# A change to a kernel

A Trainium2 kernel in raw Bass. Each change is traced through the code before it is run; then its result is given, and at the end why.

## The inputs

From the reference program:

~~~python
D_MODEL = 1024
BATCH = 1
SEQ = 256
DEPTH = 1
N_FOX_HEADS = 8
FOX_HEAD_DIM = 64
FOX_WIDTH = N_FOX_HEADS * FOX_HEAD_DIM
N_DIFF_HEADS = 4
DIFF_QK_DIM = 64
DIFF_V_DIM = 2 * DIFF_QK_DIM
DIFF_QK_WIDTH = N_DIFF_HEADS * 2 * DIFF_QK_DIM
DIFF_WIDTH = N_DIFF_HEADS * DIFF_V_DIM
MIX_WIDTH = FOX_WIDTH + DIFF_WIDTH
IN_SIZES = (FOX_WIDTH, FOX_WIDTH, FOX_WIDTH, N_FOX_HEADS,
            DIFF_QK_WIDTH, DIFF_QK_WIDTH, DIFF_WIDTH)
IN_WIDTH = sum(IN_SIZES)
IN_SPLITS = tuple(int(v) for v in np.cumsum(IN_SIZES)[:-1])
ROPE_THETA = 500000.0
ROPE_DIM = DIFF_QK_DIM // 4
D_FF = 2816
FFN_RESIDUAL_WEIGHT = 0.5
Q_BLOCK = 128
RMS_EPS = 1e-6
HG_HEADS = 8
HG_DK = 128
HG_DV = 128
HG_WIDTH = HG_HEADS * HG_DK
HG_CHUNK = 64
AT_HEADS = 8
AT_DH = 128
AT_WIDTH = AT_HEADS * AT_DH
MOBA_BLOCK = 256
MOBA_TOPK = 3
Q_CHUNK = 16
REL_BUCKETS = 32
REL_MAX_DIST = 128
D_FF_2 = -(-8 * D_MODEL // (3 * 256)) * 256
N_BRANCH = 2
NORM_EPS = 1e-6
IN_COLS = sum(IN_SIZES_2)
def setup_inputs(seed=0):
    out = dict(first_inputs(seed))
    for name, value in second_inputs(seed + 1).items():
        if name != "x":
            out[name + "_2"] = value
    return out
def setup_inputs(seed=0):
    import zlib
    import numpy as np
    out = dict(_drawn_inputs(seed))
    spreads = {}
    factors = {'ffn1_post_g': 3.858,
     'mix_post_g': 3.547,
     'fox_forget_b': 8.0,
     'diff_lambda_q1': 8.0,
     'diff_subln_g': 4.626,
     'ffn2_pre_g': 5.476,
     'ffn2_post_g': 7.928,
     'attn_norm_g_2': 5.625,
     'hg_out_norm_g_2': 8.0,
     'q_norm_g_2': 8.0,
     'k_norm_g_2': 8.0,
     'rel_bias_table_2': 5.003,
     'ffn_norm_g_2': 5.363}
    for name, (base, spread) in spreads.items():
        noise = np.random.default_rng([zlib.crc32(name.encode()), seed]).standard_normal(out[name].shape)
        drawn = base * np.exp(spread * noise) if base else spread * noise
        out[name] = __import__('jax').numpy.asarray(drawn.astype(out[name].dtype))
    for name, factor in factors.items():
        out[name] = (out[name] * factor).astype(out[name].dtype)
    return out
~~~

## The kernel

This version passes the check below. Parts that the changes do not touch are left out, as marked.

~~~python
from contextlib import ExitStack
import numpy as np
import concourse.bass as bass
from concourse import mybir
F32 = mybir.dt.float32
F32R = mybir.dt.float32r
BF16 = mybir.dt.bfloat16
U8 = mybir.dt.uint8
ALU = mybir.AluOpType
ACT = mybir.ActivationFunctionType
AX = mybir.AxisListType.X
P = 128
S = 256
TT = S // P
D = 1024
KT = D // P
D_FF = 2816
FC = 256
NC = D_FF // FC
BLK = 512
RING = 3
PIECE = 2048
# ... lines 23 to 25 left out
REL_BUCKETS, REL_MAX_DIST = 32, 128
# ... lines 27 to 31 left out
TOEP = 384
AUG = 64 + 2
FQ, FK, FV, DQ, DK, DV, MIX = (512 * n for n in range(7))
# ... lines 35 to 48 left out
T_FFN1, T_WIN, T_WOUT, T_FFN2, T_WIN2, T_WHG, T_WAT, T_WOUT2, T_FFN3 = range(9)
# ... lines 50 to 52 left out
FILLS = [DIFF_FIRST if u == T_WOUT else BY_HALF if u in (T_FFN1, T_WOUT2) else BY_TILE for u in range(9)]
C_ID, C_TRI, C_ONES, C_MASK, C_COS, C_SIN, C_SAME = 0, 128, 256, 384, 512, 528, 544
C_END = 608
# ... lines 56 to 71 left out
G_TURN, G_QG, G_KG, G_GAM, G_END = 0, 72, 73, 74, 90
def constants():
    c = np.zeros((P, C_END), np.float32)
    row, col = np.arange(P)[:, None], np.arange(P)[None, :]
    c[:, C_ID:C_ID + P] = row == col
    c[:, C_TRI:C_TRI + P] = row <= col
    c[:, C_ONES:C_ONES + P] = 1.0
    c[:, C_MASK:C_MASK + P] = np.where(col > row, MASKED, 0.0)
    inv = np.float32(ROPE_THETA) ** (-np.arange(0, 16, 2, dtype=np.float32) / np.float32(16))
    ang = np.arange(S, dtype=np.float32)[:, None] * inv[None, :].astype(np.float32)
    for t in range(TT):
        c[:, C_COS + 8 * t:C_COS + 8 * t + 8] = np.cos(ang[t * P:(t + 1) * P])
        c[:, C_SIN + 8 * t:C_SIN + 8 * t + 8] = np.sin(ang[t * P:(t + 1) * P])
    c[:, C_SAME:C_SAME + HALF] = row % HALF == np.arange(HALF)[None, :]
    lv = np.zeros((P, N_RADIX, QN), np.float32)
    for r, m in enumerate(RADIX):
        for i, (at, n) in enumerate(((QX, 3 * m), (QY, 2 * m), (QZ, m))):
            of_block = (np.arange(n * HALF // (4 * m)) // n)[None, :]
            lv[:, r, at:at + of_block.size] = (row % HALF // (4 * m) == of_block) & (row // m % 4 == i)
    dist = 255 - np.arange(S)
    exact = REL_BUCKETS // 2
    nf = np.maximum(dist, 1).astype(np.float32)
    large = exact + (np.log(nf / exact) / np.log(REL_MAX_DIST / exact) * (REL_BUCKETS - exact)).astype(np.int32)
    bucket = np.where(dist < exact, dist, np.minimum(large, REL_BUCKETS - 1))
    hot = (np.arange(REL_BUCKETS)[:, None] == bucket[None, :]).astype(np.float32)
    return c, lv, hot
def per(ap, m):
# ... lines 99 to 105 stand in the diff
        def sem(name):
            return ctx.enter_context(nc.semaphore(name))
        level = sb("level", [P, N_RADIX, QN], U8)
        id16 = sb("id16", [P, P], BF16)
        mx = sb("mx", [P, 8])
        nmx = sb("nmx", [P, 8])
        x = sb("x", [P, TT, D])
        raw = sb("raw", [P, RING, PIECE])
        whi = sb("whi", [P, RING, PIECE], F32R)
        wlo = sb("wlo", [P, RING, PIECE], F32R)
        act_in = sb("act_in", [P, KT, 2, S], F32R)
        act_hi, act_lo = act_in[:, :, 0, :], act_in[:, :, 1, :]
        xs = sb("xs", [P, TT, D])
        tmp = sb("tmp", [P, 2, BLK])
        junk = sb("junk", [P, D], BF16)
        post = sb("post", [P, D])
        with nc.sbuf_tensor("proj_rounded", [P, TT, PROJ], F32R) as proj_rounded:
            pass
        proj = sb("proj", [P, TT, PROJ])
        with ExitStack() as ffn_part:
            sil, hid = (ffn_part.enter_context(nc.sbuf_tensor(n, [P, TT, FC], F32)) for n in ("sil", "hid"))
# ... lines 127 to 129 left out
        q_sb = sb("att_q", [P, 2, S])
        k_sb = sb("att_k", [P, 2, S])
        e_sb = sb("att_e", [P, 2, 3 * P])
        pT_sb = sb("att_pT", [P, 2, 3 * P])
        dec_sb = sb("att_dec", [P, 2, 3 * P])
        fixed = sb("fixed", [P, G_END + C_END])
# ... lines 136 to 147 stand in the diff
        lam = sb("lam", [P, 8])
        sums = sb("sums", [P, 62])
        post_ms = sb("post_ms", [P, TT])
        ms = sb("ms", [P, 32])
        rstd = sb("rstd", [P, 60])
        warm = sb("warm", [P, 5])
        den = sb("den", [P, 4])
        rden = sb("rden", [P, 12])
        acc = ctx.enter_context(nc.psum_tensor("acc", [P, TT, 2, BLK], F32))
        gu = ctx.enter_context(nc.psum_tensor("gu", [P, TT, BLK], F32))
        tp = ctx.enter_context(nc.psum_tensor("tp", [P, 2, BLK], F32))
        def block_banks(g):
            b = g - 6
            if b < 6:
                return [gu, acc[:, 0, :, :], acc[:, 1, :, :], acc[:, 0, :, :], tp, acc[:, 0, :, :]][g] if b < 0 else \
                    [gu, acc[:, 0, :, :], acc[:, 1, :, :]][b % 3]
            return [gu, tp][b % 2] if b < 14 else [acc[:, 0, :, :], tp][b % 2]
        def evac_n(g):
            return g + 1 - (4 if g > 7 else 0)
        def head_banks(n):
            return [acc[:, 1, :, :], gu, acc[:, 0, :, :], acc[:, 1, :, :], gu, acc[:, 0, :, :], acc[:, 1, :, :], tp][n]
        def head_places(tile, at, i):
            return tile[:, :, at + i * P:at + (i + 1) * P]
        FORMER = {3: 1, 5: 3, 14: 12, 15: 13, 16: 14, 17: 15, 18: 16, 19: 17, 21: 19, 22: 20, 23: 21}
        def right_of(ap, m):
            return ap.rearrange("p (b two m) -> p b two m", two=2, m=m)[:, :, 1, :]
# ... lines 174 to 180 stand in the diff
        raw_in = [sem(f"raw_in{s}") for s in range(RING)]
        hi_ready, lo_ready, piece_used = sem("hi_ready"), sem("lo_ready"), sem("piece_used")
        row_product, row_copied, row_padded = sem("row_product"), sem("row_copied"), sem("row_padded")
        row_out, rows_spread, bias_in, post_in = sem("row_out"), sem("rows_spread"), sem("bias_in"), sem("post_in")
        dve_setup, act_setup = sem("dve_setup"), sem("act_setup")
        src_ready, turn_full, turn_scaled = sem("src_ready"), sem("turn_full"), sem("turn_scaled")
        act_hi_ready, act_lo_ready = sem("act_hi_ready"), sem("act_lo_ready")
# ... lines 188 to 240 left out
        turned = acc[:, 1, :, :]
        def pair(p):
            return (1, 0, 2)[p // 4], p % 4
        def score_banks(p):
            return tp if p in (4, 6) else gu
# ... lines 246 to 249 left out
        def late_half(p, h):
            return gu[:, h, 0:S] if pair(p)[0] == 1 else late(p)[:, h * S:(h + 1) * S]
        def early_half(p, h):
            return gu[:, h, S:S + P] if pair(p)[0] == 1 else early(p)[:, h * P:(h + 1) * P]
        def late_both(p):
            return gu[:, :, 0:S] if pair(p)[0] == 1 else heads(late(p), 2)
        def early_both(p):
            return gu[:, :, S:S + P] if pair(p)[0] == 1 else heads(early(p), 2)
        def o_place(p, h, t):
            if pair(p)[0] == 0:
                return score_banks(p)[:, 1, S + (2 * h + t) * 64:S + (2 * h + t + 1) * 64]
            if pair(p)[0] == 1:
                return gu[:, 1 - t, 0:P]
            return gu[:, 0, (2 * h + t) * P:(2 * h + t + 1) * P]
        def wout_banks(b):
            return (acc[:, 0, :, :], tp)[b]
        def total(m, t, b):
            return wout_banks(b)[:, t, :] if m == 1 else acc[:, t, b, :]
# ... lines 268 to 292 left out
        def fill_bank(u, i):
            if u == T_WOUT:
                return (gu if i < 2 else acc[:, 1, :, :])[:, i % 2, :]
            return {T_FFN2: acc[:, 1, :, :], T_WHG: acc[:, 1, :, :], T_WOUT2: gu}.get(u, tp)[:, i % 2, :]
# ... lines 297 to 303 stand in the diff
        def first_gain(i, a):
            at = G_TURN + 4 * FILLS[T_FFN1][i][1] + a
            return cols[:, at:at + 1]
        def scaled_n(f):
# ... lines 308 to 312 left out
        X_TURNS = [T_FFN1, T_WIN, T_FFN2, T_WIN2, T_FFN3]
        def last_hT(h, t):
            return h[:, 2 * t:2 * t + 2, P:2 * P]
        gate, row = tmp[:, 0, :].rearrange("p (a n) -> p a n", a=2), tmp[:, 1, 0:S]
        turned_rstd, turned_hid = acc[:, 1, 0, 0:S], acc[:, 1, 1, :].rearrange("p (a n) -> p a n", a=2)
# ... lines 318 to 328 left out
        for name in ("pre0", "post0", "pre1", "diff", "post1", "pre2", "post2", "pre3", "moba_q", "moba_k", "hg",
# ... lines 330 to 332 left out
            elif name in ("moba_q", "moba_k"):
# ... lines 334 to 378 left out
        def _(sp):
            def load(k, r, parts):
                if k >= RING:
                    sp.wait_ge(lo_ready, k - RING + 1 + 3 * r)
                for dst, src in parts:
                    sp.dma_start(dst, src).then_inc(raw_in[k % RING], 16)
            def gate_up(f, k, r, c, j):
                dst = raw[:, k % RING, :].rearrange("p (k n) -> p k n", k=4)
                load(k, r, [(dst[:, :, w * FC:(w + 1) * FC],
                             m.rearrange("(k p) n -> p k n", p=P)[:, 4 * j:4 * j + 4, bass.ds(c * FC, FC)])
                            for w, m in enumerate((wg_d[f], wu_d[f]))])
            def gate_or_up(w, k, r, c):
                dst = raw[:, k % RING, :].rearrange("p (k n) -> p k n", k=KT)
                load(k, r, [(dst[:, 4 * a:4 * a + 4, :],
                             w.rearrange("(k p) n -> p k n", p=P)[:, 4 * a:4 * a + 4, bass.ds(c * FC, FC)])
                            for a in range(2)])
            def down(f, k, r, c):
                dst = raw[:, k % RING, :].rearrange("p (k n) -> p k n", k=2)
                load(k, r, [(dst[:, w, :], wd_d[f][bass.ds(c * FC + w * P, P), :]) for w in range(2)])
            def x_part(t, h):
                sp.dma_start(x[:, t, h * BLK:(h + 1) * BLK], x_d[t * P:(t + 1) * P, h * BLK:(h + 1) * BLK])\
                  .then_inc(x_in[2 * t + h], 16)
            def half_piece(j, a):
                dst = raw[:, j, :].rearrange("p (k n) -> p k n", k=4)
# ... lines 403 to 413 stand in the diff
                x_part(1, 1)
                half_piece(1, 1)
            def ffn(f, n0):
                if f == 0:
# ... lines 418 to 421 left out
                gate_or_up(wg_d[f], n0 + 2, 0, 1)
                if f == 0:
                    sp.dma_start(fixed[:, G_END + P:], fixed_d[:, G_END + P:]).then_inc(fixed_in, 16)
                gate_or_up(wu_d[f], n0 + 3, 0, 1)
                down(f, n0 + 4, 0, 0)
                with sp.Fori(2, NC - 1) as c:
                    gate_or_up(wg_d[f], n0 + 5, c - 2, c)
                    down(f, n0 + 6, c - 2, c - 1)
                    gate_or_up(wu_d[f], n0 + 7, c - 2, c)
# ... lines 431 to 435 left out
            def wide(w, k, r, col, j):
                dst = raw[:, k % RING, :].rearrange("p (k n) -> p k n", k=4)
                src = w.rearrange("(k p) n -> p k n", p=P)
                load(k, r, [(dst[:, 2 * a:2 * a + 2, :], src[:, 4 * j + 2 * a:4 * j + 2 * a + 2, bass.ds(col, BLK)])
# ... lines 440 to 447 left out
            def post_gain(m):
                if m:
                    sp.wait_ge(x_half, 2 * TT * m)
                else:
                    sp.wait_ge(dve_setup, 1)
                sp.dma_start(post[:, :], post_d[m:m + 1, :].to_broadcast([P, D])).then_inc(post_in, 16)
# ... lines 454 to 466 left out
            for n in range(HG_PIECES):
                gate_or_up(win2_d, N_WIN2 + 4 + n, 0, (HF if n < 4 else HQ) // FC + n % 4)
            with sp.Fori(2, 6) as i:
# ... lines 470 to 474 left out
            for t in range(TT):
                for b in range(2):
                    for c in range(2 if t and b else 1):
                        sp.wait_ge(x_half, bank_n(4, t, b) + c)
                        at = slice(b * BLK + c * S, b * BLK + (c + 1) * S) if t and b else slice(b * BLK, (b + 1) * BLK)
                        sp.dma_start(out_d[t * P:(t + 1) * P, at], x[:, t, at]).then_inc(out_in, 16)
            sp.wait_ge(out_in, 16 * (2 * TT + 1))
        @block.tensor
        def _(pe):
# ... lines 484 to 518 left out
            def turn_by_rows(banks, a, src):
                for n in range(2):
                    at = slice(64 * n, 64 * n + 64)
                    mm = pe.transpose(banks[:, n, 64 * a:64 * a + 64], src[at, :], idn[at, at])
                return mm
            def fill(u, i, src):
# ... lines 525 to 528 left out
                for a in range(4):
                    mm = pe.transpose(fill_bank(u, i)[:, a * P:(a + 1) * P], src(t, 4 * h + a), idn)
                mm.then_inc(turn_full, 1)
            def fills(u, src, *which):
                for i in which:
                    fill(u, i, src)
# ... lines 535 to 541 left out
            def warm_up(n):
                for _ in range(n):
                    pe.matmul(gu[:, 1, :], junk[:, 0:P], junk[:, 0:BLK], start=True, stop=True)
            def first_block():
                u = T_FFN1
                def turn(i):
                    t, h = FILLS[u][i]
                    pe.wait_ge(x_in[2 * t + h], 16)
# ... lines 550 to 560 stand in the diff
                    pe.matmul(gu[:, t, :], hi, w_hi, start=j == 0 and a == 0, stop=False)
                    pe.matmul(gu[:, t, :], lo, w_hi, start=False, stop=False)
                    if rests is not None:
                        pe.wait_ge(*rests)
                    return pe.matmul(gu[:, t, :], hi, w_lo, start=False, stop=j == 1 and a == 3)
                pe.wait_ge(warm_ready, 1)
                warm_up(7)
# ... lines 568 to 584 stand in the diff
                pe.wait_ge(part_hi, 3)
                product(0, 0, 2, rests=(part_lo, 3))
                pe.wait_ge(hi_ready, 1)
# ... lines 588 to 593 stand in the diff
                pe.wait_ge(part_hi, 4)
                product(1, 0, 0, rests=(part_lo, 4))
                product(1, 0, 1)
                pe.wait_ge(hi_ready, 2)
                product(1, 0, 2, rests=(lo_ready, 2))
# ... lines 599 to 623 left out
            def ffn(f, n0, u_next):
# ... lines 625 to 631 left out
                def turn_last(t):
                    pe.wait_ge(h_ready, h0 + 2 * NC - 1 + t)
                    for a in range(2):
                        mm = pe.transpose(gu[:, t, a * P:(a + 1) * P], hid[:, t, a * P:(a + 1) * P], idn)
# ... lines 636 to 655 left out
                def down(k, r, hT, first, t, ends=False):
# ... lines 657 to 659 left out
                    for a in range(2):
                        for b in range(2):
                            mm = three(acc[:, t, b, :], *hT(a, t), w_hi[:, a, b * BLK:(b + 1) * BLK],
# ... lines 663 to 666 left out
                def last_down(k, t):
# ... lines 668 to 670 left out
                    for b in range(2):
                        if t and b and u_next is None:
                            for c in range(2):
                                at = slice(b * BLK + c * S, b * BLK + (c + 1) * S)
                                for a in range(2):
                                    mm = three(gu[:, c, 0:S], *of_last(a, t), w_hi[:, a, at], w_lo[:, a, at],
# ... lines 677 to 679 left out
                        for a in range(2):
                            mm = three(acc[:, t, b, :], *of_last(a, t), w_hi[:, a, b * BLK:(b + 1) * BLK],
# ... lines 682 to 709 left out
                half(k + 1, 0, tp, 1, 0).then_inc(gu_first, 1)
# ... lines 711 to 988 left out
            pe.matmul(tp[:, 1, P:S], f[1], tri, start=False, stop=True).then_inc(decay_sum, 1)
# ... lines 990 to 1077 left out
            for b in range(2):
                half(N_WOUT2 + 2 + b, 0, acc[:, :, b, :], 1, 0, T_WOUT2).then_inc(acc_bank, 1)
# ... lines 1080 to 1088 left out
        def _(act):
            def hi(k, r=0):
# ... lines 1091 to 1095 left out
                act.activation(split_weights(k)[0], raw[:, k % RING, :], ACT.Copy).then_inc(hi_ready, 1)
            def fills(u, *which):
                if u in TURN_AFTER:
                    act.wait_ge(piece_used, TURN_AFTER[u])
                for i in which:
                    f = turn_n(u) + i
                    act.wait_ge(turn_scaled, scaled_n(f))
                    act.activation(turned_place(u, *FILLS[u][i])[0], heads(tmp[:, f % 2, :], 4), ACT.Copy)\
                       .then_inc(act_hi_ready, 1)
# ... lines 1105 to 1138 left out
            def ffn(f, n0, n1):
                h0, s0, t0 = 2 * f * NC, 2 * f * (NC - 2), f * (2 * NC - 1)
                def edge_silu(k, c, t):
# ... lines 1142 to 1147 left out
                    act.activation(sil[:, t, :], (tp if c else gu)[:, t, 0:FC], ACT.Silu, scale=rstd[:, t:t + 1])                       .then_inc(sil_ready, 1)
# ... lines 1149 to 1152 left out
                def hidden(c, a):
                    act.wait_ge(h_ready, h0 + 2 * c + 1 + a)
                    act.activation(hT_hi[:, a, :], hid[:, a, :], ACT.Copy).then_inc(hT_hi_ready, 1)
# ... lines 1156 to 1166 left out
                act.activation(row, turned_rstd, ACT.Copy).then_inc(rstd_row, 1)
                act.wait_ge(hT_full, 3 * f + 1)
                act.activation(hT_hi[:, :, :], turned_hid, ACT.Copy).then_inc(hT_hi_ready, 1)
# ... lines 1170 to 1191 left out
                for t in range(TT):
# ... lines 1193 to 1195 left out
                    act.activation(last_hT(act_hi, t), heads(gu[:, t, 0:S], 2), ACT.Copy).then_inc(hT_hi_ready, 1)
            def evac(g, used, dst):
                act.wait_ge(piece_used, used)
                src = block_banks(g)[:, 0, :]
# ... lines 1200 to 1212 left out
            def q_out(p):
                kind, i = pair(p)
                act.wait_ge(qkT_full, p + 1)
                if kind == 1:
                    act.activation(q_sb[:, 0, :], turned[:, 0, 0:S], ACT.Copy, scale=FOX_SCALE).then_inc(qT_ready, 1)
# ... lines 1218 to 1224 left out
            def exps(p):
# ... lines 1226 to 1229 left out
                src = logits(p)
# ... lines 1231 to 1247 left out
            def weights_out(p):
# ... lines 1249 to 1252 left out
                act.activation(pT_sb[:, 0, 0:n], turned[:, 0, 0:n], ACT.Copy).then_inc(pT_a, 1)
            def diff_and_fox():
                def first_out(p):
# ... lines 1256 to 1258 left out
                    act.activation(proj[:, 0, MIX + BLK + p * P:MIX + BLK + (p + 1) * P], o_place(p, 0, 0), ACT.Copy,
                                   scale=rden[:, n + 2:n + 3]).then_inc(o_first, 1)
                def squares(i):
                    act.wait_ge(o_out, i + 1)
                    act.wait_ge(o_first, i + 1)
                    for t in range(TT):
                        src = proj[:, t, MIX + BLK + i * P:MIX + BLK + (i + 1) * P]
                        n = 2 * i + t
                        ins = act.activation(junk[:, n * P:(n + 1) * P], src, ACT.Square, accum_out=sums[:, 2 + n:3 + n])
# ... lines 1268 to 1311 left out
            def rounded_out(p):
                act.wait_ge(pv_done, p + 1)
                act.activation(attn_hi(p - 8), heads(gu[:, 0, :], 2), ACT.Copy).then_inc(attn_hi_ready, 1)
# ... lines 1315 to 1337 left out
                    for h in here[2]:
                        after(n0, g0, h)
                return here[1]
            def load_table(n, function):
# ... lines 1342 to 1364 stand in the diff
                act.dma_start(row_d, proj[0:8, 0, 0:TOEP]).then_inc(row_out, 16)
# ... lines 1366 to 1383 stand in the diff
            first_hi(1, 2, 2)
            fills(T_FFN1, 3)
            hi(2)
            ffn(0, N_FFN1, N_WIN)
            act.wait_ge(row_out, 16)
            act.dma_start(skew_d.rearrange("(p h n) -> p h n", p=P, h=8),
                          row_d.rearrange("(o h) n -> o h n", o=1).to_broadcast([P, 8, TOEP])).then_inc(rows_spread, 16)
# ... lines 1391 to 1419 left out
            act.activation(head_row, tp[:, 0, 0:S], ACT.Copy).then_inc(rstd_row, 1)
# ... lines 1421 to 1439 left out
            def spread(r, t):
# ... lines 1441 to 1445 left out
                for i, at in ((1, QY), (0, QX), (2, QZ)):
                    n = (3 - i) * m
                    place = hg_queries(t)[:, :, at:at + n * HALF // (4 * m)].rearrange("p h (b n) -> p h b n", n=n)
                    ins = act.activation(place[:, :, :, 0:m], q[:, :, :, (i + 1) * m:(i + 2) * m], ACT.Copy)
# ... lines 1450 to 1465 left out
            def unpack(t):
                act.wait_ge(hg_copied, product_n(N_RADIX - 1, t))
                for a in range(2):
                    at = slice(a * HALF, (a + 1) * HALF)
                    ins = act.activation(attnT[at, 2 * t, :, at], heads(packed(t)[at, :], 8), ACT.Copy)
# ... lines 1471 to 1473 left out
            for t in range(TT):
                act.activation(attnT[0:HALF, 2 * t, :, HALF:P], heads(acc[t * HALF:(t + 1) * HALF, 0, 0, :], 8), ACT.Copy)\
# ... lines 1476 to 1485 left out
            act.activation(attnT[:, 1, :, :], heads(acc[:, 0, :, :].rearrange("p b n -> p (b n)"), 8), ACT.Copy)\
# ... lines 1487 to 1491 left out
            for t in range(TT):
                act.wait_ge(hg_o, t + 1)
                act.wait_ge(head_sums, head_n("moba_k", t))
                act.activation(xs[:, t, :], acc[:, t, :, :].rearrange("p b n -> p (b n)"), ACT.Square)\
# ... lines 1496 to 1528 left out
        def _(pool):
# ... lines 1530 to 1554 left out
            def ffn(f):
                h0, s0 = 2 * f * NC, 2 * f * (NC - 2)
                pool.wait_ge(rstd_row, rstd_rows(f))
                with pool.Fori(1, NC - 1) as c:
                    for a in range(2):
                        pool.wait_ge(gate_sum, s0 + 2 * c - 1 + a)
                        pool.tensor_tensor(gate[:, a, :], gate[:, a, :], row, ALU.mult).then_inc(gate_scaled, 1)
                        pool.wait_ge(sil_ready, h0 + 2 * c + 1 + a)
                        pool.tensor_tensor(sil[:, a, :], sil[:, a, :], row, ALU.mult).then_inc(sil_scaled, 1)
            def odd_heads(a, one):
# ... lines 1565 to 1571 stand in the diff
            pool.dma_start(rows[:, :], rows_d.to_broadcast([P, R_END])).then_inc(tail_in, 16)
            pool.dma_start(post[:, 0:N_RADIX * QN], level_d).then_inc(tail_in, 16)
            norm("pre0")
            odd_heads(fox_q, -1.0)
            odd_heads(fox_k, 1.0)
# ... lines 1577 to 1595 left out
            pool.dma_start(bass.AP(tensor=row_d.tensor, offset=0, ap=[[S, 8], [1, S]]), decay_rows).then_inc(aug_out, 16)
            pool.wait_ge(aug_out, 16)
            for a, r in ((fox_q, 0), (fox_k, 1)):
                for h, at in ((0, 64), (1, 0)):
                    pool.dma_start(a[h][at + r:at + r + 1, :, :], bass.AP(tensor=row_d.tensor, offset=h * S, ap=[[8 * S, 1], [2 * S, 4], [1, S]]))                        .then_inc(aug_in, 16)
# ... lines 1601 to 1634 left out
            for t in range(TT):
                pool.dma_start(heads(proj[:, t, HI:HI + D], 8),
                             bass.AP(tensor=skew_d.tensor, offset=P - 1 + t * P,
# ... lines 1638 to 1642 left out
        def _(dve):
# ... lines 1644 to 1648 left out
            def lo(k, r=0):
                dve.wait_ge(hi_ready, k + 1 + 3 * r)
                w_hi, w_lo = split_weights(k)
                dve.tensor_tensor(w_lo, raw[:, k % RING, :], w_hi.bitcast(F32), ALU.subtract).then_inc(lo_ready, 1)
            def half_lo(k, b):
                dve.wait_ge(hi_ready, k + 1)
                w_hi, w_lo = (w[:, b * PIECE // 2:(b + 1) * PIECE // 2] for w in split_weights(k))
                ins = dve.tensor_tensor(w_lo, raw[:, k % RING, b * PIECE // 2:(b + 1) * PIECE // 2], w_hi.bitcast(F32),
# ... lines 1657 to 1659 left out
            def fill_scaled(u, i):
                f = turn_n(u) + i
                dve.wait_ge(turn_full, f + 1)
# ... lines 1663 to 1667 left out
            def fill_rest(u, i):
                f = turn_n(u) + i
                dve.wait_ge(act_hi_ready, f + 1)
                hi, rest = turned_place(u, *FILLS[u][i])
                dve.tensor_tensor(rest, heads(tmp[:, f % 2, :], 4), hi.bitcast(F32), ALU.subtract)\
                   .then_inc(act_lo_ready, 1)
# ... lines 1674 to 1704 left out
            def residual(j, t, b):
                await_bank(dve, j, t, b)
                dve.tensor_tensor(columns(x, t, b), columns(x, t, b), acc[:, t, b, :], ALU.add).then_inc(x_half, 1)
# ... lines 1708 to 1732 left out
            def ffn(f, n0, n1):
# ... lines 1734 to 1742 left out
                def gate_parts(k, r, c, a):
# ... lines 1744 to 1747 left out
                    dve.tensor_reduce(gate[:, a, :], tp[:, a, :].rearrange("p (two n) -> p n two", two=2), AX, ALU.add)                       .then_inc(gate_sum, 1)
                def up_parts(k, r, c, a):
# ... lines 1750 to 1753 left out
                    dve.tensor_reduce(hid[:, a, :], gu[:, a, :].rearrange("p (two n) -> p n two", two=2), AX, ALU.add)                       .then_inc(up_sum, 1)
# ... lines 1755 to 1796 left out
            def evac(g, used, dst):
                dve.wait_ge(piece_used, used)
                src = block_banks(g)[:, 1, :]
# ... lines 1800 to 1828 left out
            def maxima(p, late_found=False):
                dve.wait_ge(scores_done, p + 1)
                lt, el = late_both(p), early_both(p)
                if p >= 8:
                    if p >= 10:
                        dve.wait_ge(exp_done, p - 1)
                    i, dst = p - 8, logits(p)
# ... lines 1836 to 1916 left out
            def diff_and_fox():
# ... lines 1918 to 1966 left out
                fill_rest(T_WOUT, 0)
# ... lines 1968 to 1972 left out
                fill_rest(T_WOUT, 1)
# ... lines 1974 to 2020 left out
            def first_lo(j, a, n):
# ... lines 2022 to 2024 left out
                else:
                    dve.wait_ge(part_hi, a + 1 if j == 0 else 4)
                w_hi, w_lo = split_weights(j)
                dve.tensor_tensor(w_lo[:, cut], raw[:, j, cut], w_hi[:, cut].bitcast(F32), ALU.subtract)\
# ... lines 2029 to 2038 stand in the diff
                    ins.then_inc(act_lo_ready if a == 3 else tile_lo, 1)
            def first_setup():
                dve.wait_ge(tail_in, 16 * 3)
                dve.wait_ge(fixed_in, 16)
# ... lines 2043 to 2045 left out
                dve.wait_ge(act_setup, 1)
                dve.tensor_tensor(fgw_split[:, :, 1, :], fgw[:, :, :], fgw_split[:, :, 0, :].bitcast(F32), ALU.subtract)\
                   .then_inc(dve_setup, 1)
                g = cols[:, G_TURN + 8 * T_WOUT + 4:G_TURN + 8 * T_WOUT + 8]
                link(dve.tensor_scalar(g, g, 1.0 - LAM_INIT, None, ALU.mult))
# ... lines 2051 to 2066 stand in the diff
            lo(2)
            ffn(0, N_FFN1, N_WIN)
            norms_between(0, T_WIN, N_WIN)
            dve.wait_ge(rstd_ready, norm_n("pre1", 1))
            dve.wait_ge(row_out, 16)
# ... lines 2072 to 2074 left out
            dve.tensor_copy(tmp[0:16, 1, 0:S], tp[0:16, 0, 0:S]).then_inc(gate_copied, 1)
# ... lines 2076 to 2087 left out
            for t in range(TT):
                ins = dve.scalar_tensor_tensor(out=lf[:, 2, t, :], in0=tp[:, 0, P * t + 8:P * t + 16],
                                               scalar=rstd[:, t:t + 1], in1=rows[:, R_FB:R_FB + 8], op0=ALU.mult, op1=ALU.add)
            link(ins)
            for t in range(TT):
                ins = dve.scalar_tensor_tensor(out=lf[:, 1, t, :], in0=tp[:, 0, P * t:P * t + 8],
# ... lines 2094 to 2108 left out
            for h in range(4, 11):
                after(N_WIN, 0, h)
                if h == 9:
                    dve.wait_ge(decay_sum, 1)
                    dve.tensor_copy(decay_rows, tp[0:8, 1, 0:S]).then_inc(aug_ready, 1)
# ... lines 2114 to 2125 left out
            def summed(i):
# ... lines 2127 to 2133 left out
                elif i >= 10:
# ... lines 2135 to 2297 left out
            def merge_hg(b):
                dve.wait_ge(piece_used, N_WHG + 2 + 2 * b)
                dve.wait_ge(merge_gates, TT)
                for t in range(TT):
                    total, gate = (proj[:, t, col + b * BLK:col + (b + 1) * BLK] for col in (HI, G0))
                    dve.tensor_tensor(total, acc[:, t, b, :], gate, ALU.mult).then_inc(merged, 1)
            def merge_at(b):
# ... lines 2305 to 2307 left out
                link(dve.tensor_tensor(gate, (gu, tp)[b][:, :, :], gate, ALU.mult))
# ... lines 2309 to 2331 left out
            link(dve.tensor_tensor(last, last, acc[:, 1, 1, :], ALU.add))
            residual(4, 1, 0)
            dve.wait_ge(last_part, 1)
            dve.tensor_tensor(last[:, 0:S], last[:, 0:S], gu[:, 0, 0:S], ALU.add).then_inc(x_half, 1)
            dve.wait_ge(piece_used, N_END)
            dve.tensor_tensor(last[:, S:BLK], last[:, S:BLK], gu[:, 1, 0:S], ALU.add).then_inc(x_half, 1)
def kernel(**inputs):
    import concourse.bacc as bacc
    from concourse.bass_utils import run_bass_kernel_spmd
    def of(name, *shape):
        return np.ascontiguousarray(np.asarray(inputs[name]).reshape(shape))
    const, lv, hot_np = constants()
    one = np.ones((P, 8), np.float32)
    def by_feature(name):
        return of(name, KT, P).T
    def of_head(name, times):
        return np.repeat(of(name, P, 1), times, axis=1)
    packed_cols = np.concatenate([
# ... lines 2350 to 2352 left out
        by_feature("ffn_norm_g_2"), of("q_norm_g_2", P, 1), of("k_norm_g_2", P, 1),
        of("hg_lb_gamma_2", 2, KT, P).transpose(2, 0, 1).reshape(P, 16)], axis=1)
    packed_rows = np.concatenate([
        of(n, 1, 64) for n in ("diff_lambda_q1", "diff_lambda_k1", "diff_lambda_q2", "diff_lambda_k2")
    ] + [of("fox_forget_b", 1, 8)], axis=1)
    arrays = {"x": of("x", S, D)}
    for f, names in enumerate((("ffn1_w_gate", "ffn1_w_up", "ffn1_w_down"),
                               ("ffn2_w_gate", "ffn2_w_up", "ffn2_w_down"),
                               ("w_ffn_gate_2", "w_ffn_up_2", "w_ffn_down_2"))):
        for what, name in zip(("gate", "up"), names):
            arrays[f"{what}{f}"] = of(name, D, D_FF)
        arrays[f"down{f}"] = of(names[2], D_FF, D)
    arrays["w_in"] = of("w_in", D, 3080)
    arrays["w_out"] = of("w_out", D, D)
    arrays["w_in_2"] = of("w_in_2", D, PROJ)
    for name in ("w_branch_hg_2", "w_branch_attn_2", "w_out_2"):
        arrays[name] = of(name, D, D)
# ... lines 2370 to 2378 stand in the diff
    skew = nc.dram_tensor("skew", (P * 8 * TOEP,), F32, kind="Internal").ap()
# ... lines 2380 to 2386 stand in the diff
~~~

## The check

Each version is built for the chip and then run in the instruction-level simulator with its race detector on. The run must end, and the outputs must be finite and agree with the reference within bounds. A version can fail by a data race, a semaphore race, a deadlock, NaN or inf, wrong values, a read of memory that it has not written, or a refusal by the build. The simulator fills memory that was never written with NaN and refuses most reads of bytes that still belong to an earlier tile.

## Change 1, to the kernel above

~~~diff
--- before.py
+++ after.py
@@ -99,7 +99,7 @@
     n = ap.shape[1]
     return ap.rearrange("p (k o) -> p k o", o=1).to_broadcast([ap.shape[0], n, m])
 def build(nc, x_d, wg_d, wu_d, wd_d, win_d, wout_d, win2_d, whg_d, wat_d, wout2_d,
-          fixed_d, rows_d, post_d, rel_d, level_d, hot_d, out_d, row_d, skew_d):
+          fixed_d, rows_d, post_d, bias_parts_d, level_d, out_d, row_d, skew_d):
     with ExitStack() as ctx:
         def sb(name, shape, dt=F32):
             return ctx.enter_context(nc.sbuf_tensor(name, shape, dt))
@@ -136,12 +136,12 @@
         idn, cols, rest = fixed[:, 0:P], fixed[:, P:P + G_END], fixed[:, P + G_END:P + G_END + C_END - P]
         tri, ones, mask = (rest[:, C - P:C] for C in (C_TRI, C_ONES, C_MASK))
         same = rest[:, C_SAME - P:C_SAME - P + HALF]
-        hot = sb("hot", [REL_BUCKETS, S])
+        bias_parts = sb("bias_parts", [REL_BUCKETS, S + 8])
+        hot, rel = bias_parts[:, 0:S], bias_parts[:, S:S + 8]
         mask16 = sb("mask16", [P, P], BF16)
         fgw = sb("fgw", [P, KT, 8])
         fgw_split = sb("fgw_split", [P, KT, 2, 8], F32R)
         rows = sb("rows", [P, R_END])
-        rel = sb("rel", [REL_BUCKETS, 8])
         mhalf = sb("mhalf", [P, 32])
         lf = sb("lf", [P, 9, TT, 8])
         lb = sb("lb", [P, 8, 8])
@@ -174,7 +174,7 @@
         def heads(ap, n):
             return ap.rearrange("p (h n) -> p h n", h=n)
         x_in = [sem(f"x_in{i}") for i in range(2 * TT)]
-        part_in = [sem(f"part_in{i}") for i in range(4)]
+        part_in = [sem(f"part_in{i}") for i in range(5)]
         tile_turned, tile_hi, tile_lo = sem("tile_turned"), sem("tile_hi"), sem("tile_lo")
         part_hi, part_lo, warm_ready, fixed_in = sem("part_hi"), sem("part_lo"), sem("warm_ready"), sem("fixed_in")
         head_in, bias_parts_in, tail_in = sem("head_in"), sem("bias_parts_in"), sem("tail_in")
@@ -297,7 +297,9 @@
         def rows_joined(banks):
             return banks.rearrange("p two (a m) -> p a two m", m=64)
         def first_bank(i, a):
-            return tp[:, a // 2, a % 2 * P:(a % 2 + 1) * P] if i else acc[:, a // 2, a % 2, 0:P]
+            if i and a in (0, 3):
+                return tp[:, 0, a // 3 * P:(a // 3 + 1) * P]
+            return acc[:, 0, a - 1, 0:P] if i else acc[:, a // 2, a % 2, 0:P]
         def first_place(i, a):
             t, h = FILLS[T_FFN1][i]
             return [x[:, 4 * h + a, t * P:(t + 1) * P] for x in (act_hi, act_lo)]
@@ -403,11 +405,14 @@
                 for w, m in enumerate((wg_d[0], wu_d[0])):
                     sp.dma_start(dst[:, 2 * a:2 * a + 2, w * FC:(w + 1) * FC],
                                  m.rearrange("(k p) n -> p k n", p=P)[:, 4 * j + 2 * a:4 * j + 2 * a + 2, 0:FC])\
-                      .then_inc(part_in[2 * j + a], 16)
+                      .then_inc(part_in[2 * j + a + 1], 16)
+            def first_gate(a):
+                sp.dma_start(raw[:, 0, a * BLK:a * BLK + FC], wg_d[0][a * P:(a + 1) * P, 0:FC]).then_inc(part_in[a], 16)
             def first_pieces():
                 x_part(0, 0)
-                half_piece(0, 0)
+                first_gate(0)
                 x_part(1, 0)
+                first_gate(1)
                 half_piece(0, 1)
                 x_part(0, 1)
                 half_piece(1, 0)
@@ -550,11 +555,14 @@
                     if i >= 2:
                         fill(u, i, from_x)
                         return
-                    for a in range(4):
+                    for a in ((0, 3, 1, 2) if i else range(4)):
+                        if i and a == 2:
+                            pe.wait_ge(tile_lo, 2)
                         mm = pe.transpose(first_bank(i, a), from_x(t, 4 * h + a), idn)
-                        if a < 3 and (i == 0 or a == 1):
+                        if a == (2 if i else 3):
+                            mm.then_inc(turn_full, 1)
+                        elif not i or a:
                             mm.then_inc(tile_turned, 1)
-                    mm.then_inc(turn_full, 1)
                 def product(j, t, a, rests=None):
                     w_hi, w_lo = (w.rearrange("p (k n) -> p k n", k=4)[:, a, :] for w in split_weights(j))
                     hi, lo = (place[:, a, :] for place in turned_place(u, t, j))
@@ -568,17 +576,16 @@
                 pe.wait_ge(head_in, 16)
                 turn(0)
                 warm_up(3)
-                pe.wait_ge(bias_parts_in, 16 * 2)
-                pe.matmul(gu[0:8, 1, 0:S], rel[:, :], hot[:, :], start=True, stop=True).then_inc(row_product, 1)
+                pe.wait_ge(bias_parts_in, 16)
+                pe.matmul(tp[0:8, 1, 0:S], rel, hot, start=True, stop=True).then_inc(row_product, 1)
                 for a in range(2):
                     pe.wait_ge(tile_lo, 1 + a)
                     pe.wait_ge(part_hi, 1 + a)
                     product(0, 0, a, rests=(part_lo, 1 + a))
                     if a == 0:
                         turn(1)
-                pe.wait_ge(row_copied, 1)
                 for a in range(2):
-                    pe.wait_ge(tile_lo, 4 + a)
+                    pe.wait_ge(tile_lo, 3 + a)
                     product(0, 1, a)
                 turn(2)
                 filled(u, 1)
@@ -588,6 +595,7 @@
                 product(0, 0, 3, rests=(lo_ready, 1))
                 filled(u, 2)
                 product(0, 1, 2)
+                pe.wait_ge(row_copied, 1)
                 turn(3)
                 product(0, 1, 3).then_inc(piece_used, 1)
                 filled(u, 3)
@@ -1342,23 +1350,22 @@
                 act.activation(warm[:, n:n + 1], mhalf[:, 0:1], function)
             def first_hi(j, a, n):
                 cut = slice(a * BLK, (a + n) * BLK)
-                act.wait_ge(part_in[2 * j + a // 2], 32)
+                act.wait_ge(part_in[a if j == 0 and a < 2 else 2 * j + a // 2 + 1], 32)
                 act.activation(split_weights(j)[0][:, cut], raw[:, j, cut], ACT.Copy)\
                    .then_inc(hi_ready if a + n == 4 else part_hi, 1)
             def first_turned(i, *tiles):
                 for a in tiles:
-                    if a == 3 or i and a == 2:
+                    if a == (2 if i else 3):
                         act.wait_ge(turn_full, i + 1)
                     else:
-                        act.wait_ge(tile_turned, 4 if i else a + 1)
+                        act.wait_ge(tile_turned, (4, 5, 5, 4)[a] if i else a + 1)
+                    if i and a == 3:
+                        act.wait_ge(tile_lo, 3)
                     ins = act.activation(first_place(i, a)[0], first_bank(i, a), ACT.Copy, scale=first_gain(i, a))
-                    if a == 3:
-                        ins.then_inc(act_hi_ready, 1)
-                    elif i == 0 or a == 1:
-                        ins.then_inc(tile_hi, 1)
+                    ins.then_inc(act_hi_ready if a == 3 else tile_hi, 1)
             def row_from_bank():
                 act.wait_ge(row_product, 1)
-                act.activation(proj[0:8, 0, 0:S], gu[0:8, 1, 0:S], ACT.Copy).then_inc(row_copied, 1)
+                act.activation(proj[0:8, 0, 0:S], tp[0:8, 1, 0:S], ACT.Copy).then_inc(row_copied, 1)
             def first_setup():
                 act.wait_ge(row_copied, 1)
                 act.wait_ge(row_padded, 1)
@@ -1366,18 +1373,22 @@
                 act.wait_ge(tail_in, 16 * 3)
                 act.activation(fgw_split[:, :, 0, :], fgw[:, :, :], ACT.Copy).then_inc(act_setup, 1)
             act.dma_start(fixed[:, 0:G_END + P], fixed_d[:, 0:G_END + P]).then_inc(head_in, 16)
-            for dst, src in ((hot[:, :], hot_d), (rel[:, :], rel_d)):
-                act.dma_start(dst, src).then_inc(bias_parts_in, 16)
+            act.dma_start(bias_parts[:, :], bias_parts_d).then_inc(bias_parts_in, 16)
+            for a in range(2):
+                act.dma_start(raw[:, 0, a * BLK + FC:(a + 1) * BLK], wu_d[0][a * P:(a + 1) * P, 0:FC]).then_inc(part_in[a], 16)
             act.wait_ge(pool_step, 1)
             load_table(0, ACT.Silu)
-            first_turned(0, 0, 1, 2)
+            first_turned(0, 0)
             first_hi(0, 0, 1)
+            first_turned(0, 1)
+            first_hi(0, 1, 1)
+            first_turned(0, 2)
+            first_turned(1, 0, 1)
             first_turned(0, 3)
-            first_hi(0, 1, 1)
-            row_from_bank()
-            first_turned(1, 0, 1, 2, 3)
+            first_turned(1, 2, 3)
             first_hi(0, 2, 1)
             first_hi(0, 3, 1)
+            row_from_bank()
             first_hi(1, 0, 2)
             fills(T_FFN1, 2)
             x_sums(0, 0)
@@ -1565,7 +1576,7 @@
                 link(pool.memset(a[1][0:64, :, :], 0.0))
                 link(pool.memset(a[1][0:2, :, :], one))
             link(pool.memset(mhalf[:, :], -0.5))
-            pool.wait_ge(part_in[3], 32)
+            pool.wait_ge(part_in[4], 32)
             with nc.allow_non_contiguous_dma(reason="eight columns"):
                 pool.dma_start(fgw[:, :, :], win_d.rearrange("(k p) n -> p k n", p=P)[:, :, FOX_GATE:FOX_GATE + 8])\
                     .then_inc(tail_in, 16)
@@ -2029,10 +2040,10 @@
                    .then_inc(lo_ready if a + n == 4 else part_lo, 1)
             def first_rest(i, *tiles):
                 for a in tiles:
-                    if a == 3 or i and a == 2:
+                    if a == 3:
                         dve.wait_ge(act_hi_ready, i + 1)
                     else:
-                        dve.wait_ge(tile_hi, 4 if i else a + 1)
+                        dve.wait_ge(tile_hi, 3 * i + a + 1)
                     hi, rest = first_place(i, a)
                     ins = dve.scalar_tensor_tensor(out=rest, in0=first_bank(i, a), scalar=first_gain(i, a),
                                                    in1=hi.bitcast(F32), op0=ALU.mult, op1=ALU.subtract)
@@ -2051,16 +2062,18 @@
             dve.memset(junk[:, 0:BLK], 0.0).then_inc(warm_ready, 1)
             dve.memset(lf[:, 5:9, :, :], 0.0)
             dve.memset(proj[0:8, 0, S:TOEP], MASKED).then_inc(row_padded, 1)
-            first_rest(0, 0, 1, 2)
+            first_rest(0, 0)
             first_lo(0, 0, 1)
-            first_rest(0, 3)
+            first_rest(0, 1)
             first_lo(0, 1, 1)
-            first_rest(1, 0, 1, 2, 3)
+            first_rest(1, 0, 1)
+            first_rest(0, 2, 3)
+            first_rest(1, 2, 3)
             first_lo(0, 2, 1)
             first_lo(0, 3, 1)
             fill_scaled(T_FFN1, 2)
+            fill_rest(T_FFN1, 2)
             first_lo(1, 0, 2)
-            fill_rest(T_FFN1, 2)
             fill_scaled(T_FFN1, 3)
             first_lo(1, 2, 2)
             fill_rest(T_FFN1, 3)
@@ -2370,9 +2383,8 @@
     arrays["fixed"] = np.concatenate([const[:, 0:P], packed_cols, const[:, P:]], axis=1)
     arrays["packed_rows"] = np.ascontiguousarray(packed_rows)
     arrays["post_gains"] = np.concatenate([of(n, 1, D) for n in ("ffn1_post_g", "mix_post_g", "ffn2_post_g")], axis=0)
-    arrays["rel_table"] = of("rel_bias_table_2", REL_BUCKETS, 8)
+    arrays["bias_parts"] = np.concatenate([hot_np, of("rel_bias_table_2", REL_BUCKETS, 8)], axis=1)
     arrays["level_masks"] = lv.reshape(P, -1)
-    arrays["one_hot"] = hot_np
     nc = bacc.Bacc("TRN2", target_bir_lowering=False, num_devices=1)
     d = {n: nc.dram_tensor("in_" + n, a.shape, mybir.dt.from_np(a.dtype), kind="ExternalInput").ap() for n, a in arrays.items()}
     out = nc.dram_tensor("out", (S, D), F32, kind="ExternalOutput").ap()
@@ -2380,7 +2392,7 @@
     row = nc.dram_tensor("bias_rows", (8, TOEP), F32, kind="Internal").ap()
     build(nc, d["x"], [d[f"gate{f}"] for f in range(3)], [d[f"up{f}"] for f in range(3)],
           [d[f"down{f}"] for f in range(3)], d["w_in"], d["w_out"], d["w_in_2"], d["w_branch_hg_2"],
-          d["w_branch_attn_2"], d["w_out_2"], d["fixed"], d["packed_rows"], d["post_gains"], d["rel_table"],
-          d["level_masks"], d["one_hot"], out, row, skew)
+          d["w_branch_attn_2"], d["w_out_2"], d["fixed"], d["packed_rows"], d["post_gains"], d["bias_parts"],
+          d["level_masks"], out, row, skew)
     r = run_bass_kernel_spmd(nc, [{"in_" + n: a for n, a in arrays.items()}], core_ids=[0])
     return r.results[0]["out"].reshape(1, S, D)
~~~

### Trace

1. Hunks in order.
- `build` signature: `rel_d`, `hot_d` become `bias_parts_d`.
- SBUF: `bias_parts` [32, 264] replaces `hot` and `rel`, which become slices of it.
- `part_in`: four semaphores become five.
- `first_bank`: fill 1 tiles 0 and 3 go to `tp[:, 0]` columns 0:128 and 128:256; tile 1 to `acc[:, 0, 0]`; tile 2 to `acc[:, 0, 1]`. Fill 0 keeps the four `acc` banks.
- SP: `half_piece` indexes `part_in[2j+a+1]`; `first_gate(0/1)` replaces `half_piece(0, 0)`.
- PE `turn`: fill 1 order 0, 3, 1, 2, with a `tile_lo` 2 wait before tile 2.
- PE main: bias product into `tp[0:8, 1, 0:S]`; waits `tile_lo` 3, 4; the `row_copied` wait moves to before `turn(3)`.
- ACT: new waits, two up-projection loads, reordered calls, `row_from_bank` later.
- Pool: waits `part_in[4]`.
- DVE: new `tile_hi` counts, reordered calls.
- Host: `bias_parts` concatenated.

2. Are the loads complete before use? For j=0, a=0 or 1, `part_in[a]` receives 16 from `first_gate(a)` and 16 from ACT's load, and `first_hi` waits 32. The columns are `a*512 : a*512+256` and `a*512+256 : (a+1)*512`, with weight rows a*128 onward, which is the gate/up layout of `half_piece`. For (0,2) and (0,3) the index is 2, fed by `half_piece(0,1)`; (1,0) gives 3; (1,2) gives 4. All match. The Trainium skill warns about two in-flight DMAs sharing a semaphore; here the wait is for the full sum of both, so an early partial count cannot meet it. `part_in[4]` on Pool is the old `part_in[3]`, renumbered.

3. Bias operands: the host concatenates 256 one-hot columns and 8 table columns, so `hot` is 0:S and `rel` is S:S+8. A single DMA adds 16 and PE waits 16. The product is [8, 256] in `tp` bank 1. Both operands start at partition 0. This is legal.

4. `tile_turned`, on PE: fill 0 tiles 0, 1, 2 give 1, 2, 3 and tile 3 gives `turn_full` 1. Fill 1 tile 0 gives nothing (`elif not i or a` is false), tile 3 gives 4, tile 1 gives 5, tile 2 gives `turn_full` 2. ACT waits `(4, 5, 5, 4)[a]`: tiles 0 and 3 wait 4, tile 1 waits 5, tile 2 waits `turn_full` 2. So ACT does not touch `tp` bank 0 until both of its transposes are done.

5. `tile_hi`, on ACT: (0,0)=1, (0,1)=2, (0,2)=3, (1,0)=4, (1,1)=5, (0,3) gives `act_hi_ready` 1, (1,2)=6, (1,3) gives `act_hi_ready` 2. DVE waits `3 * i + a + 1`: 1, 2, 4, 5, 3, then `act_hi_ready` 1, then 6, then `act_hi_ready` 2. Every wait names its own producer.

6. `tile_lo`, on DVE: (0,0)=1, (0,1)=2, (1,0)=3, (1,1)=4, (0,2)=5, (0,3) gives `act_lo_ready` 1, (1,2)=6, (1,3) gives `act_lo_ready` 2. PE products of fill 1 tiles 0 and 1 wait 3 and 4, as needed.

7. Reuse of `acc` by fill 1: is tile 1 written over fill 0 tile 0 too early? `turn(1)` runs after `pe.wait_ge(tile_lo, 1)`, by which time ACT and DVE have both read `acc[:, 0, 0]`. Tile 2 follows `pe.wait_ge(tile_lo, 2)`, likewise for `acc[:, 0, 1]`. Both are ordered.

8. Two readers of `tp` bank 0: ACT's read of (1,3) waits `tile_lo` 3, after DVE's read of (1,0); DVE's read of (1,3) waits `act_hi_ready` 2. The readers are kept apart. The row copy reads bank 1, a different bank.

9. Deadlock? PE inside `turn(1)` waits `tile_lo` 2, needing `tile_hi` 2 and `part_hi` 1. ACT supplies these from `turn(0)`'s results and loads. ACT's `tile_lo` 3 needs `tile_hi` 4, issued earlier on ACT. `row_from_bank` needs only `row_product`, long issued; PE's `row_copied` wait comes after `filled(u, 2)`, whose ACT part precedes `row_from_bank`. DVE's `fill_rest(T_FFN1, 2)` ahead of `first_lo(1, 0, 2)` waits on ACT's `fills(T_FFN1, 2)`, which waits only on the preceding scaling. No cycle appears.

10. Bank `gu[:, 1]`: the bias product has left it, so `product(0, 1, 0)` follows only PE's own `warm_up`. Dropping the early `row_copied` wait is sound for `gu`. For `tp` bank 1, `turn(3)` writes `tp[:, 1, :]` and `row_copied` now stands directly before it. Closed.

11. `tp` bank 0 under `turn(2)`: `fill_bank(T_FFN1, 2)` is `tp[:, 0, :]`, and its four transposes write columns 0:512, covering 128:256, where fill 1 tile 3 lies. Has tile 3 been read by then? PE waits before `turn(2)`, `warm_ready` and the earlier load waits aside: `tile_lo` 1, `part_hi` 1, `part_lo` 1, `tile_lo` 2, `part_hi` 2, `part_lo` 2, `tile_lo` 3, `tile_lo` 4, and `x_in` of the new part. `tile_lo` 4 is DVE's (1,1), which needs ACT's (1,1). After that point ACT still has to run (0,3), (1,2), (1,3), and DVE has (0,2), (0,3), (1,2), (1,3). None of the listed waits covers either read of (1,3).

12. Does `filled(u, 1)` cover it? It is the wait for fill 0's completion, and it stands after `turn(2)`. In the earlier version bank 0 held fill 1 tiles 0 and 1, and the old waits `tile_lo` 4 and 5 were exactly those two; tile 3 sat in bank 1, written by `turn(3)` after `filled(u, 2)`. The move of tile 3 to bank 0 lost that order.

13. Could `fill` wait itself? Its first lines (525 to 528) are left out. A wait on the fill two back, fill 0, would not help: `act_lo_ready` 1 comes from (0,3), ahead of (1,3) on DVE. The printed lines show no order.

14. Consequence: PE's write of `tp[:, 0, 128:256]` is unordered against ACT's and DVE's reads of tile 3. By the Trainium skill's PSUM page, a TensorE write beside an engine access in one bank and quadrant is a collision, even at other columns.

15. Forecast: counts, loads and cycles close, and the host side agrees. The one fault is the unordered overwrite of fill 1 tile 3 in `tp` bank 0 by `turn(2)`. A data race should be reported first; wrong values would be a later symptom. The doubt left is the unprinted opening of `fill`.

Verdict before the run: it fails with a data race (chance of passing: 14 in 100).

### Result

The version failed with a data race.

~~~text
PsumBankConflict: PSUM bank conflict (core 0): PE WRITE(tp) and the earlier Activation READ(tp) both use PSUM bank 6, partitions 0-31, and nothing orders them: the earlier instruction is Activation instruction #15 and engine PE is only synchronized with Activation instructions through #12.
Prior Instruction I-4212 : ACT Activation wait:S[tile_lo]>=3 out=[dt.float32r@act_in_set+1664:[[4096, 128], [1, 128]]] in=[dt.float32@tp_set+128:[[1024, 128], [1, 128]], 0, dt.float32@fixed_set+131:[[698, 128], [1, 1]], 0] func=ActivationFunctionType.Copy  update:S[act_hi_ready]++1
Current Instruction I-557 :  PE Matmult wait:S[x_in1]>=16 out=[dt.float32@tp_set:[[1024, 128], [1, 128]]] in=[dt.float32@fixed_set:[[698, 128], [1, 128]], dt.float32@x_set+512:[[2048, 128], [1, 128]]] start_tensor_calc=True stop_tensor_calc=True is_transpose=True tile_size=(128, 128) tile_position=(0, 0) 
~~~

## Trying a fix

Step 11 found it: Activation #15, I-4212, is the `tp` read of fill 1 tile 3, and I-557 opens `turn(2)`; `tile_lo` 4 reaches only #12. PE needs `act_lo_ready` 2 first, which covers both readers; an explicit wait needs no guess about `filled`.

~~~diff
--- before.py
+++ after.py
@@ -588,4 +588,5 @@
                     pe.wait_ge(tile_lo, 3 + a)
                     product(0, 1, a)
+                pe.wait_ge(act_lo_ready, 2)
                 turn(2)
                 filled(u, 1)
~~~

DVE raises `act_lo_ready` to 2 at its read of (1,3), itself after ACT's read, so `turn(2)` follows both. All that DVE and ACT need up to there comes from `turn(0)`, `turn(1)` and loads, so no cycle arises; the third increment follows `turn(2)`. `tp` bank 1 is guarded by `row_copied`, and the reused `acc` banks by `tile_lo`. The remaining risk is a second fault in left-out lines. Chance of passing: 88 in 100.

The patched version passed the check.

The pass bears out the cause and shows no second fault in the patched version, which was not run on a chip. The try's list of what DVE and ACT need leaves out ACT's earlier `act.wait_ge(pool_step, 1)`, which the failing run had already passed. The wait cures the fault and waits for no later read than it needs: DVE's read of tile (1,3) is the last read of `tp` bank 0 before `turn(2)`. Since DVE reads (0,2), (0,3) and (1,2) before it, `turn(2)` gives up its overlap with those reads too. The new placement and the load split stay.

## Why change 1 failed

The rule is the PSUM page's of the Trainium skill: a TensorE write and a ScalarE read in one bank and quadrant at once raise an error and can corrupt data, so the two must be ordered, and here the write has to follow the last read of the tiles in bank 0. Before the change, `tile_lo` 4 and 5 ended the reads of bank 0. On trn2 an overlap could end with that error and wrong values; the failing version was not run there.

The trace in hindsight. The forecast was right. Steps 11 and 12 decided it and hold: `tile_lo` 4 is DVE's (1,1), and `filled(u, 1)` comes after `turn(2)` and waits only for fill 0. Step 14 speaks of columns 128:256; the checker stopped one transpose sooner, at columns 0:128, which that step's same-bank clause already covers. Step 13 rested on left-out lines of `fill`; the message settles that doubt, since no order through ACT #15 existed there. The failing run stopped too early to settle the freedom from deadlock in step 9; the patched version ran to its end with the same counts and one more wait, which supports it.

To carry over. When a change moves a tile to another PSUM bank, list every read there that shares a quadrant with the next write, and check that this write is ordered after each of them, since waits that fitted the old placement may cover other tiles.
